# A change to a kernel

A Trainium2 kernel in raw Bass. Each change is traced through the code before it is run; then its result is given, and at the end why.

## The inputs

From the reference program:

~~~python
D_MODEL = 1024
BATCH = 1
SEQ = 256
DEPTH = 2
CHUNK = 64
N_A_LAYERS = DEPTH // 2
N_B_LAYERS = DEPTH - N_A_LAYERS
A_HEADS = 8
A_HEAD_DIM = D_MODEL // A_HEADS
B_HEADS = 16
B_HEAD_DIM = D_MODEL // B_HEADS
LEFT_CHUNKS = 8
BAND = (LEFT_CHUNKS + 1) * CHUNK
REL_MIN = -(CHUNK - 1)
REL_MAX = 256
N_REL = REL_MAX - REL_MIN + 1
ATTN_SCALE = B_HEAD_DIM ** -0.5
N_GROUPS = 4
EXPERTS_PER_GROUP = 8
N_EXPERTS = N_GROUPS * EXPERTS_PER_GROUP
TOP_K = 2
D_EXPERT = 512
MOE_BLOCK = 256
D_PLE = 256
EPS = 1e-6
NEG_INF = -1e30
kernel_name = "yoco_hgrn2_chunkattn_hiermoe"
_drawn_inputs = setup_inputs
def setup_inputs(seed: int = 0) -> dict:
    key = jax.random.key(seed)
    ks = jax.random.split(key, 24)
    f32 = jnp.float32
    D, F, E, G = D_MODEL, D_EXPERT, N_EXPERTS, N_GROUPS
    def nrm(k, shape, scale):
        return jax.random.normal(k, shape, f32) * scale
    def gain(k, shape):
        return 1.0 + 0.05 * jax.random.normal(k, shape, f32)
    return {
        "x": nrm(ks[0], (BATCH, SEQ, D), 1.0),
        "p": nrm(ks[1], (DEPTH, BATCH, SEQ, D_PLE), 1.0),
        "a_w_in": nrm(ks[2], (N_A_LAYERS, D, 4 * D), D ** -0.5),
        "a_lb_logits": nrm(ks[3], (N_A_LAYERS + 1, D), 0.1),
        "a_out_norm": gain(ks[4], (N_A_LAYERS, D)),
        "a_w_o": nrm(ks[5], (N_A_LAYERS, D, D), D ** -0.5),
        "kv_norm": gain(ks[6], (D,)),
        "w_kv": nrm(ks[7], (D, 2 * D), D ** -0.5),
        "b_w_q": nrm(ks[8], (N_B_LAYERS, D, D), D ** -0.5),
        "b_rel_bias": nrm(ks[9], (N_B_LAYERS, B_HEADS, N_REL), 0.5),
        "b_w_o": nrm(ks[10], (N_B_LAYERS, D, D), D ** -0.5),
        "norm_mix": gain(ks[11], (DEPTH, D)),
        "norm_ffn": gain(ks[12], (DEPTH, D)),
        "norm_ple": gain(ks[13], (DEPTH, D)),
        "moe_w_group": nrm(ks[14], (DEPTH, D, G), D ** -0.5),
        "moe_b_group": nrm(ks[15], (DEPTH, G), 0.01),
        "moe_w_expert": nrm(ks[16], (DEPTH, D, E), D ** -0.5),
        "moe_b_expert": nrm(ks[17], (DEPTH, E), 0.01),
        "moe_w_gate": nrm(ks[18], (DEPTH, E, D, F), D ** -0.5),
        "moe_w_up": nrm(ks[19], (DEPTH, E, D, F), D ** -0.5),
        "moe_w_down": nrm(ks[20], (DEPTH, E, F, D), F ** -0.5),
        "ple_w_proj": nrm(ks[21], (DEPTH, D_PLE, D), D_PLE ** -0.5),
        "ple_w_gate": nrm(ks[22], (DEPTH, D, D), D ** -0.5),
        "final_norm": gain(ks[23], (D,)),
    }
def setup_inputs(seed=0):
    import zlib
    import numpy as np
    out = dict(_drawn_inputs(seed))
    spreads = {}
    factors = {'kv_norm': 3.638, 'norm_ple': 3.227, 'moe_b_group': 8.0, 'moe_b_expert': 5.076}
    for name, (base, spread) in spreads.items():
        noise = np.random.default_rng([zlib.crc32(name.encode()), seed]).standard_normal(out[name].shape)
        drawn = base * np.exp(spread * noise) if base else spread * noise
        out[name] = __import__('jax').numpy.asarray(drawn.astype(out[name].dtype))
    for name, factor in factors.items():
        out[name] = (out[name] * factor).astype(out[name].dtype)
    return out
~~~

## The kernel

This version passes the check below. Parts that the changes do not touch are left out, as marked.

~~~python
from contextlib import ExitStack
import concourse.bass as bass
from concourse import mybir
F32 = mybir.dt.float32
F32R = mybir.dt.float32r
I32 = mybir.dt.int32
ALU = mybir.AluOpType
ACT = mybir.ActivationFunctionType
AX = mybir.AxisListType.X
P = 128
D = 1024
SEQ = 256
NT = SEQ // P
NC = D // P
CHUNK = 64
BANK = 512
A_HEADS = 8
HALF_A = A_HEADS // 2
B_HEADS = 16
B_DIM = D // B_HEADS
HALF_B = B_HEADS // 2
ATTN_SCALE = B_DIM ** -0.5
N_REL = 320
D_PLE = 256
GROUPS = 4
PER_GROUP = 8
EXPERTS = GROUPS * PER_GROUP
D_EXPERT = 512
ROUTES = GROUPS + EXPERTS
EPS = 1e-6
MASKED = -1e30
SLOTS = 32
BATCH_E = P // SLOTS
COLS = P // SLOTS
RING = 8
SLOT = NC * BANK
BODY_E = 8
# ... lines 38 to 47 stand in the diff
        self.eng, self.sem, self.base, self.n = eng, sem, base, 0
    def link(self, ins):
        self.n += 1
        ins.then_inc(self.sem, 1)
        self.eng.wait_ge(self.sem, self.base + self.n)
# ... lines 53 to 57 left out
def build(nc, x, p, a_w_in, a_lb_logits, a_out_norm, a_w_o, kv_norm, w_kv, b_w_q, b_rel_bias,
# ... lines 59 to 61 left out
    with ctx:
        def sb(name, shape, dt=F32):
            return ctx.enter_context(nc.sbuf_tensor(name, shape, dt))
        def sem(name):
            return ctx.enter_context(nc.semaphore(name))
        def sems(name):
            return [sem(f"{name}{layer}") for layer in range(2)]
        ring = sb("ring", [P, RING, SLOT])
        xs = sb("xs", [P, NT, D])
# ... lines 71 to 78 stand in the diff
        ones = sb("ones", [P, P])
        causal = sb("causal", [P, P])
# ... lines 81 to 84 left out
        w_route = sb("w_route", [P, 2, NC, ROUTES])
        b_route = sb("b_route", [P, 2, ROUTES])
        gains = sb("gains", [P, 7, NC])
# ... lines 88 to 92 left out
        root = sb("root", [P, NT])
        rstd = sb("rstd", [P, NT])
# ... lines 95 to 98 left out
        def view(at, n):
            return work[:, at:at + n]
# ... lines 101 to 113 left out
        routeT = xs_flat.rearrange("p (c s) -> p c s", c=NC)
# ... lines 115 to 121 left out
        y_sb = view(2176, 1024)
        rank = view(3200, 64).rearrange("p (t e) -> p t e", t=NT)
# ... lines 124 to 129 stand in the diff
        g_max, g_sum, g_w, top1, top2, top_d, top_x, top_s, w_1, w_2 = (
# ... lines 131 to 137 left out
        p_tok = view(4096, 512).rearrange("p (t m) -> p t m", t=NT)
        pT = view(4608, 512).rearrange("p (k s) -> p k s", k=NT)
        sig = view(5120, 1024).rearrange("p (t n) -> p t n", t=NT)
# ... lines 141 to 153 left out
        acc = ctx.enter_context(nc.psum_tensor("acc", [P, NT, D], F32))
        pb = ctx.enter_context(nc.psum_tensor("pb", [P, 4, BANK], F32))
        x_in, small_in, route_in, late_in = sem("x_in"), sem("small_in"), sem("route_in"), sem("late_in")
        p_in = sem("p_in")
        landed = [sem(f"landed{s}") for s in range(RING)]
# ... lines 159 to 165 stand in the diff
        dve_step = sem("dve_step")
# ... lines 167 to 172 stand in the diff
            sem(n) for n in ("exp_done", "kinv_ready", "ktail_ready", "qdec_ready", "v_ready", "og_ready"))
        kt_ps, kt_ready, at_ps, at_ready, kv_ps, st_ready = (
            sem(n) for n in ("kt_ps", "kt_ready", "at_ps", "at_ready", "kv_ps", "st_ready"))
        o_ps, osq_done, oms_ready, oroot_ready, o_ready = (
            sem(n) for n in ("o_ps", "osq_done", "oms_ready", "oroot_ready", "o_ready"))
        ot_ps, ot_ready, added = sem("ot_ps"), sem("ot_ready"), sem("added")
        pt_ps, pt_ready = sem("pt_ps"), sem("pt_ready")
# ... lines 180 to 182 left out
            sems(n) for n in ("pick_ready", "pgt_ps", "pgt_ready", "xg_ps", "xg_ready", "h_ps"))
# ... lines 184 to 191 stand in the diff
        fin_ready = sem("fin_ready")
        def over_d(w):
            return w.rearrange("(p c) n -> p c n", c=NC)
        def over_rows(w):
            return w.rearrange("(c p) n -> p c n", p=P)
# ... lines 197 to 219 stand in the diff
            if src is None:
                return ring[:, s]
            return ring[:, s, 0:src.shape[1] * src.shape[2]].rearrange("p (c n) -> p c n", n=src.shape[2])
        QKV = ((0, 0), (1, 0), (0, 1), (0, 2), (1, 1), (1, 2))
        QKV_BANKS = (0, 2, 0, 2, 0, 0)
        def arrived(eng, key):
            s, value = place[key]
# ... lines 227 to 264 stand in the diff
            return ap.unsqueeze(len(ap.shape)).to_broadcast(list(ap.shape) + [n])
        block = ctx.enter_context(nc.Block())
        @block.sync
        def _(sp):
            def load(key, src):
                sp.dma_start(slot_of(key, src), src).then_inc(landed[place[key][0]], 16)
            def load_expert(layer, i, k):
                e = k // 3
                s = k % RING
                kind = expert_slots(e % BODY_E).index(s)
                if kind < 2:
                    w = (moe_w_gate, moe_w_up)[kind]
                    src = w[layer][i * BODY_E + e].rearrange("(p c) n -> p (c n)", c=NC)
                    dst = ring[:, s, :]
                else:
                    src = moe_w_down[layer][i * BODY_E + e].rearrange("(c p) n -> p c n", p=P)
                    dst = ring[:, s, :].rearrange("p (c n) -> p c n", c=4)
                sp.dma_start(dst, src).then_inc(moe_landed[layer][s], 16)
            def experts(layer, phase, blocks):
                rounds = sp.alloc_register(f"sp_rounds{layer}")
# ... lines 285 to 298 stand in the diff
                            sp.wait_ge(moe_freed[layer], it * BODY_E + (k // 3 + 2))
                            load_expert(layer, i, k + RING)
# ... lines 301 to 333 left out
        def _(pool):
# ... lines 335 to 354 left out
            for la in range(2):
# ... lines 356 to 367 stand in the diff
                act.dma_start(w_route[:, la, :, 0:GROUPS], over_d(moe_w_group[la])).then_inc(route_in, 16)
                act.dma_start(w_route[:, la, :, GROUPS:], over_d(moe_w_expert[la])).then_inc(route_in, 16)
# ... lines 370 to 378 stand in the diff
            norm(0, xs)
            act.wait_ge(lb_ready, 1)
            act.activation(lb[:, 2:4, :], lb[:, 2:4, :], ACT.Exp).then_inc(lbe, 1)
            def gates_f(h):
                for b in range(2):
                    act.wait_ge(pj_ps, 8 * h + b + 1)
                    act.activation(t_key[:, BANK * b:BANK * b + BANK], pb[:, b, :], ACT.Sigmoid).then_inc(sig_done, 1)
# ... lines 386 to 404 stand in the diff
                        act.wait_ge(o_ready, t + 1)
                    act.activation(og_tok[:, t], bank3((3, 0)[t], P), ACT.Silu).then_inc(og_ready, 1)
# ... lines 407 to 414 left out
            def out_squares(h):
                act.wait_ge(ktail_ready, 2)
                for t in range(NT):
                    act.wait_ge(o_ps, 2 * h + t + 1)
                    act.activation(o_sq[:, BANK * t:BANK * t + BANK], pb[:, (3, 0)[t], :],
# ... lines 420 to 455 stand in the diff
                    with act.Fori(0, BODIES) as i:
                        it = r * BODIES + i
                        for b in range(BATCHES):
                            act.wait_ge(pgt_ps[layer], it * BATCHES + (b + 1))
                            act.activation(pick_gT, pb[:, 3, 256:512], ACT.Copy).then_inc(pgt_ready[layer], 1)
                            for e in range(BATCH_E * b, BATCH_E * b + BATCH_E):
# ... lines 462 to 465 left out
                                at = SLOTS * (e % BATCH_E)
                                act.wait_ge(y_ps[layer], it * BODY_E + (e + 1))
                                for g, done in ((0, moe_freed), (1, y_act)):
# ... lines 469 to 477 stand in the diff
                                  ap=[[1, CHUNK], [N_REL, B_HEADS], [1, SEQ]])).then_inc(late_in, 16)
                    act.dma_start(bias[0:CHUNK, :, CHUNK:], bass.AP(tensor=rel.tensor, offset=rel.offset,
                                  ap=[[1, CHUNK], [N_REL, B_HEADS], [1, SEQ - CHUNK]])).then_inc(late_in, 16)
                else:
# ... lines 482 to 502 stand in the diff
                h, kind = QKV[n]
                first = QKV_BANKS[n]
# ... lines 505 to 510 left out
            def exps(n):
# ... lines 512 to 514 left out
                for t, (a, b) in ((1, (0, 256)), (0, (256, 384))):
# ... lines 516 to 547 stand in the diff
            def split(bank, hi, lo, gain=None):
                if gain is None:
                    step.link(dve.tensor_copy(hi, bank))
                    return dve.tensor_tensor(lo, bank, hi.bitcast(F32), ALU.subtract)
                step.link(dve.tensor_tensor(hi, bank, wide(gain, P), ALU.mult))
                for c in range(4):
# ... lines 554 to 571 stand in the diff
            step.link(dve.tensor_tensor(lb[:, 2:4], cols[:, 0:2 * A_HEADS].rearrange("p (r h) -> p r h", r=2),
                                        lb[:, 0].unsqueeze(1).to_broadcast([P, 2, A_HEADS]), ALU.subtract))
# ... lines 574 to 663 left out
            def first_hot(hot, dif, eq, cum):
                step.link(dve.tensor_scalar(eq, dif, 0.0, None, ALU.is_equal))
                m = eq.shape[2]
                for t in range(NT):
                    last = dve.tensor_tensor_scan(cum[:, t], ones[:, 0:m], eq[:, t], 0.0, ALU.mult, ALU.add)
                    step.link(last)
# ... lines 670 to 681 stand in the diff
# ... lines 682 to 724 left out
                with dve.Fori(0, rounds) as r:
# ... lines 726 to 756 left out
# ... lines 757 to 772 stand in the diff
            norm(3, xs)
            transposed(3, G_MIX1)
            dve.wait_ge(qkv_ps, 4)
# ... lines 776 to 816 left out
        def _(pe):
            def inject():
                for t in range(NT):
                    for j in range(2):
                        half = slice(BANK * j, BANK * j + BANK)
                        pe.matmul(acc[:, t, half], ident[:], xs[:, t, half], start=True, stop=True)
# ... lines 823 to 829 stand in the diff
# ... lines 830 to 832 left out
                            else:
# ... lines 834 to 887 stand in the diff
            pe.wait_ge(const_ready, 1)
            pe.wait_ge(small_in, 16 * 6)
            pe.transpose(pb[:, 3, 0:3 * A_HEADS], rows[:], ident[0:3 * A_HEADS, 0:3 * A_HEADS]).then_inc(cols_ps, 1)
# ... lines 891 to 894 left out
                def free(b):
                    if h == 0:
                        pe.wait_ge(ht_ready, 4)
                    else:
                        pe.wait_ge(kt_ready, 3)
# ... lines 900 to 902 left out
                def free(b):
                    if h and b == 0:
                        pe.wait_ge(sig_done, 4)
                    elif h:
                        pe.wait_ge(st_ready, 1)
# ... lines 908 to 911 left out
                def free(t):
                    if h == 0 and t == 0:
                        pe.wait_ge(sig_done, 2)
                    pe.wait_ge(qdec_ready, 2 * h + 1 + (t if h else 0))
# ... lines 916 to 918 left out
                def free(t):
                    if h == 0:
                        pe.wait_ge(qdec_ready, 2)
                    else:
                        pe.wait_ge(o_ready, t + 1)
# ... lines 924 to 984 left out
                def ready(t):
                    pe.wait_ge(o_ready, 2 * h + t + 1)
                    pe.wait_ge(v_ready, 3 + t)
# ... lines 988 to 1006 left out
# ... lines 1007 to 1028 stand in the diff
                pe.matmul(ranks[:, 0:EXPERTS], before[:], chosen[:, 0], start=True, stop=True)
                pe.matmul(ranks[:, EXPERTS:2 * EXPERTS], ones[:], chosen[:, 0], start=True, stop=False)
                pe.matmul(ranks[:, EXPERTS:2 * EXPERTS], before[:], chosen[:, 1], start=False, stop=True)
# ... lines 1032 to 1037 stand in the diff
                    with pe.Fori(0, BODIES) as i:
# ... lines 1039 to 1042 left out
            def experts(layer, it, b):
# ... lines 1044 to 1091 left out
                for t in range(NT):
                    for j in range(2):
                        last = pe.matmul(acc[:, t, BANK * j:BANK * j + BANK], pick_gT[:, P * t:P * t + P],
                                         y_sb[:, BANK * j:BANK * j + BANK], start=False, stop=True,
# ... lines 1096 to 1120 stand in the diff
            inject()
            transposes(3, 3)
# ... lines 1123 to 1129 stand in the diff
            def q_k(n):
# ... lines 1131 to 1168 left out
                def ready(t):
                    pe.wait_ge(oa_ready, 2 * h + 2)
# ... lines 1171 to 1180 left out
            heads(0)
# ... lines 1182 to 1192 stand in the diff
        'b_w_o', 'norm_mix', 'norm_ffn', 'norm_ple', 'moe_w_group', 'moe_b_group', 'moe_w_expert',
# ... lines 1194 to 1213 left out
~~~

## The check

Each version is built for the chip and then run in the instruction-level simulator with its race detector on. The run must end, and the outputs must be finite and agree with the reference within bounds. A version can fail by a data race, a semaphore race, a deadlock, NaN or inf, wrong values, a read of memory that it has not written, or a refusal by the build. The simulator fills memory that was never written with NaN and refuses most reads of bytes that still belong to an earlier tile. The race detector takes semaphore waits and drains, with what follows from them, as order. Queue order serves between TensorE's matmuls and transposes, except in the row-tile case below; on another engine it does not order a compute instruction's write after an earlier compute instruction's read, whatever the distance. It also counts as data races, when nothing orders them, two engines on one PSUM bank and 32-partition quadrant, reads included; two matmuls from different row tiles of one tiling mode into one bank and quadrant; and two Pool instructions in which different Q7 cores both read or both write the same 16 partitions, the cores being counted from each operand's start partition. A wait on an engine's compute instruction covers its earlier compute instructions. Most reads of SBUF or PSUM bytes last written under another tensor's name are refused, padding included.

## Change 1, to the kernel above

~~~diff
--- before.py
+++ after.py
@@ -38,10 +38,14 @@
 BODY_BLOCKS = 3 * BODY_E
 BODIES = EXPERTS // BODY_E
 BATCHES = BODY_E // BATCH_E
-BLOCKS_A, BLOCKS_B, BLOCKS_C = 10, 11, 3
+BLOCKS_A, BLOCKS_B, BLOCKS_C = 11, 11, 2
+PLAIN = (1, 2, 4, 5)
+PROJ = 10
 DENSE_RING = RING - 1
-QUARTERS = 4
-QUARTER = SLOT // QUARTERS
+PIECE = BANK
+PIECES = SLOT // PIECE
+SPLIT_BUFS = 4
+FIRST, REST = range(PIECES // 2), range(PIECES // 2, PIECES)
 (G_MIX0, G_MIX1, G_FFN0, G_FFN1, G_PLE0, G_PLE1, G_KV) = range(7)
 class Count:
     def __init__(self, eng, sem, base=0):
@@ -71,8 +75,8 @@
         hn = sb("hn", [P, NT, NC, P])
         hT_hi = sb("hT_hi", [P, NC, SEQ], F32R)
         hT_lo = sb("hT_lo", [P, NC, SEQ], F32R)
-        w_hi = sb("w_hi", [P, 2, QUARTER], F32R)
-        w_lo = sb("w_lo", [P, 2, QUARTER], F32R)
+        w_hi = sb("w_hi", [P, SPLIT_BUFS, PIECE], F32R)
+        w_lo = sb("w_lo", [P, SPLIT_BUFS, PIECE], F32R)
         ident = sb("ident", [P, P])
         flip = sb("flip", [P, P])
         before = sb("before", [P, P])
@@ -124,6 +128,7 @@
         gate = view(3264, 64).rearrange("p (t e) -> p t e", t=NT)
         rank8 = view(3328, 16).rearrange("p (t e) -> p t e", t=NT)
         gate8 = view(3344, 16).rearrange("p (t e) -> p t e", t=NT)
+        dump = view(0, 2048).rearrange("p (t d) -> p t d", t=NT)
         def pair(at, m):
             return view(at, NT * m).rearrange("p (t m) -> p t m", t=NT)
         logit = pair(3360, ROUTES)
@@ -159,7 +164,7 @@
         moe_landed = [[sem(f"moe_landed{la}_{s}") for s in range(RING)] for la in range(2)]
         moe_freed = sems("moe_freed")
         out_done = sem("out_done")
-        hi_ready, lo_ready, quarter_used = sem("hi_ready"), sem("lo_ready"), sem("quarter_used")
+        hi_ready, lo_ready, piece_used = sem("hi_ready"), sem("lo_ready"), sem("piece_used")
         pool_step, const_ready, zeroed, bias_mask = (
             sem("pool_step"), sem("const_ready"), sem("zeroed"), sem("bias_mask"))
         cols_ps, lb_ready, lbe = sem("cols_ps"), sem("lb_ready"), sem("lbe")
@@ -167,6 +172,7 @@
         sq_done, ms_ready, root_ready, hn_ready = (
             sem("sq_done"), sem("ms_ready"), sem("root_ready"), sem("hn_ready"))
         tr_ps, ht_ready = sem("tr_ps"), sem("ht_ready")
+        rstd_ready, normed, wroute_ready = sem("rstd_ready"), sem("normed"), sem("wroute_ready")
         pj_ps, sig_done, f_ready, ln_done, cum_ready, tail_ready = (
             sem(n) for n in ("pj_ps", "sig_done", "f_ready", "ln_done", "cum_ready", "tail_ready"))
         exp_done, kinv_ready, ktail_ready, qdec_ready, v_ready, og_ready = (
@@ -184,8 +190,8 @@
         silu_done, hid_ready, hidT_ps, hidT_ready, y_ps, y_act, y_dve, scat_done, dve_loop = (
             sems(n) for n in ("silu_done", "hid_ready", "hidT_ps", "hidT_ready", "y_ps", "y_act",
                               "y_dve", "scat_done", "dve_loop"))
-        gate_ps, proj_ps, sig_ready, xs_ready = (
-            sem(n) for n in ("gate_ps", "proj_ps", "sig_ready", "xs_ready"))
+        gate_ps, proj_ps, pp_ready, sig_ready, xs_ready = (
+            sem(n) for n in ("gate_ps", "proj_ps", "pp_ready", "sig_ready", "xs_ready"))
         qkv_ps, qkv_ready, s_ps, s_ready, e_ready, pT_ps, pT_ready, oa_ps, oa_ready = (
             sem(n) for n in ("qkv_ps", "qkv_ready", "s_ps", "s_ready", "e_ready", "pT_ps",
                              "pT_ready", "oa_ps", "oa_ready"))
@@ -197,23 +203,24 @@
         blocks_a = [over_d(a_w_in[0][:, s * D + h * 512:s * D + h * 512 + 512])
                     for h in range(2) for s in (1, 0, 2, 3)]
         blocks_a += [over_rows(a_w_o[0][512 * j:512 * j + 512, :]) for j in range(2)]
-        def embedding(layer):
-            gates = [over_d(ple_w_gate[layer][:, 512 * j:512 * j + 512]) for j in range(2)]
-            return gates + [over_rows(ple_w_proj[layer])]
-        blocks_b = embedding(0)
+        def gate_blocks(layer):
+            return [over_d(ple_w_gate[layer][:, 512 * j:512 * j + 512]) for j in range(2)]
+        blocks_a += [over_rows(ple_w_proj[0])]
+        blocks_b = gate_blocks(0)
         blocks_b += [over_d(b_w_q[0][:, 512 * h:512 * h + 512]) for h in range(2)]
         for h in range(2):
             blocks_b += [over_d(w_kv[:, a + 512 * h:a + 512 * h + 512]) for a in (0, D)]
         blocks_b += [over_rows(b_w_o[0][512 * j:512 * j + 512, :]) for j in range(2)]
-        blocks_c = embedding(1)
+        blocks_b += [over_rows(ple_w_proj[1])]
+        blocks_c = gate_blocks(1)
         assert (len(blocks_a), len(blocks_b), len(blocks_c)) == (BLOCKS_A, BLOCKS_B, BLOCKS_C)
         place, uses, dense = {}, [0] * RING, []
         for phase, blocks in (("a", blocks_a), ("b", blocks_b), ("c", blocks_c)):
             for j in range(len(blocks)):
-                s = (j - len(blocks)) % DENSE_RING
+                s = j % DENSE_RING
                 uses[s] += 1
                 place[phase, j] = s, 16 * uses[s]
-                if phase == "a" or j != 2:
+                if j != PROJ:
                     dense.append((phase, j))
         def slot_of(key, src=None):
             s = place[key][0]
@@ -227,38 +234,37 @@
             eng.wait_ge(landed[s], value)
         def wait_used(eng, phase, j):
             if (phase, j) in dense:
-                eng.wait_ge(lo_ready, QUARTERS * (dense.index((phase, j)) + 1))
+                eng.wait_ge(lo_ready, PIECES * (dense.index((phase, j)) + 1))
             else:
-                eng.wait_ge(proj_ps, 4)
+                eng.wait_ge(proj_ps, 4 if phase == "a" else 8)
         def wait_product(eng, phase, j):
-            last_two = dict(a=BLOCKS_A, b=BLOCKS_B, c=BLOCKS_C + 2)[phase] - 2
-            if j >= last_two:
-                eng.wait_ge(added, (3 if phase == "b" else 1) + j - last_two)
+            if phase != "c" and j >= 8:
+                eng.wait_ge(added, (3 if phase == "b" else 1) + j - 8)
             elif phase == "a":
                 eng.wait_ge(pj_ps, 2 * j + 2)
             elif j < 2:
                 eng.wait_ge(gate_ps, (4 if phase == "c" else 0) + 2 * j + 2)
             else:
-                eng.wait_ge(qkv_ps, 2 * (j - 3) + 2)
-        def high(act, key, quarters):
+                eng.wait_ge(qkv_ps, 2 * (j - 2) + 2)
+        def high(act, key, pieces):
             n = dense.index(key)
             arrived(act, key)
-            for u in quarters:
-                k = QUARTERS * n + u
-                m, v = divmod(k - 2, QUARTERS)
-                if m >= 0 and v < QUARTERS - 1:
-                    act.wait_ge(quarter_used, (QUARTERS - 1) * m + v + 1)
+            for u in pieces:
+                k = PIECES * n + u
+                m, v = divmod(k - SPLIT_BUFS, PIECES)
+                if m >= 0 and v < PIECES - 1:
+                    act.wait_ge(piece_used, (PIECES - 1) * m + v + 1)
                 elif m >= 0:
                     wait_product(act, *dense[m])
-                act.activation(w_hi[:, k % 2], ring[:, place[key][0], QUARTER * u:QUARTER * u + QUARTER],
+                act.activation(w_hi[:, k % SPLIT_BUFS], ring[:, place[key][0], PIECE * u:PIECE * u + PIECE],
                                ACT.Copy).then_inc(hi_ready, 1)
         def low(pool, key):
             n = dense.index(key)
-            for u in range(QUARTERS):
-                k = QUARTERS * n + u
+            for u in range(PIECES):
+                k = PIECES * n + u
                 pool.wait_ge(hi_ready, k + 1)
-                pool.tensor_tensor(w_lo[:, k % 2], ring[:, place[key][0], QUARTER * u:QUARTER * u + QUARTER],
-                                   w_hi[:, k % 2].bitcast(F32), ALU.subtract).then_inc(lo_ready, 1)
+                pool.tensor_tensor(w_lo[:, k % SPLIT_BUFS], ring[:, place[key][0], PIECE * u:PIECE * u + PIECE],
+                                   w_hi[:, k % SPLIT_BUFS].bitcast(F32), ALU.subtract).then_inc(lo_ready, 1)
         def bank3(b, m):
             return pb[:, b, :].rearrange("p (a n) -> p a n", n=m)
         def wide(ap, n):
@@ -285,14 +291,14 @@
                 sp.reg_mov(rounds, 1)
                 with sp.Fori(0, rounds) as r:
                     sp.wait_ge(moe_freed[layer], r * EXPERTS + 1)
-                    for k in range(RING):
-                        if k < DENSE_RING:
-                            wait_used(sp, phase, len(blocks) - DENSE_RING + k)
-                        elif layer == 0:
-                            sp.wait_ge(o_ps, 4)
-                        else:
-                            sp.wait_ge(s_ps, B_HEADS)
-                        load_expert(layer, 0, k)
+                    for j in range(len(blocks) - DENSE_RING, len(blocks)):
+                        wait_used(sp, phase, j)
+                        load_expert(layer, 0, place[phase, j][0])
+                    if layer == 0:
+                        sp.wait_ge(o_ps, 4)
+                    else:
+                        sp.wait_ge(s_ps, B_HEADS)
+                    load_expert(layer, 0, DENSE_RING)
                     with sp.Fori(0, BODIES - 1) as i:
                         it = r * BODIES + i
                         for k in range(BODY_BLOCKS):
@@ -356,12 +362,26 @@
                 pool.memset(more_i[:, la:la + 1], 0).then_inc(moe_freed[la], 1)
             pool.memset(view(1024, 1536), 0.0).then_inc(zeroed, 1)
             pool.memset(view(3584, 1024), 0.0).then_inc(zeroed, 1)
-            for j in range(BLOCKS_A):
-                low(pool, ("a", j))
-            pool.wait_ge(hn_ready, 6)
+            for key in dense[:BLOCKS_A - 1]:
+                low(pool, key)
+            pool.wait_ge(small_in, 16 * 6)
+            pool.wait_ge(route_in, 16 * 8)
+            for la, gain in enumerate((G_FFN0, G_FFN1)):
+                pool.tensor_tensor(w_route[:, la], w_route[:, la], wide(gains[:, gain], ROUTES),
+                                   ALU.mult).then_inc(wroute_ready, 1)
+            def normalise(layer):
+                pool.wait_ge(tr_ps, 4 * (1 + 4 * layer) + 4)
+                pool.wait_ge(rstd_ready, 2 + 3 * layer)
+                for t in range(NT):
+                    pool.tensor_scalar(hn[:, t], hn[:, t], rstd[:, t:t + 1], None, ALU.mult).then_inc(normed, 1)
+            normalise(0)
+            pool.wait_ge(sq_done, 6)
             pool.memset(bias[0:CHUNK, :, 0:CHUNK], MASKED).then_inc(bias_mask, 1)
-            for phase, j in dense[BLOCKS_A:]:
-                low(pool, (phase, j))
+            for key in dense[BLOCKS_A - 1:BLOCKS_A + BLOCKS_B - 2]:
+                low(pool, key)
+            normalise(1)
+            for key in dense[BLOCKS_A + BLOCKS_B - 2:]:
+                low(pool, key)
         @block.scalar
         def _(act):
             for la in range(2):
@@ -370,9 +390,19 @@
                 act.dma_start(b_route[:, la, 0:GROUPS], moe_b_group[la].partition_broadcast(P)).then_inc(route_in, 16)
                 act.dma_start(b_route[:, la, GROUPS:], moe_b_expert[la].partition_broadcast(P)).then_inc(route_in, 16)
             def norm(n, src):
-                for t in range(NT):
-                    act.activation(hn[:, t].rearrange("p c q -> p (c q)"), src[:, t], ACT.Square,
+                squares(src, hn[:].rearrange("p t c q -> p t (c q)"))
+                roots(n)
+            def squares(src, dump, ready=None):
+                for t in range(NT):
+                    if ready:
+                        ready(t)
+                    act.activation(dump[:, t], src[:, t], ACT.Square,
                                    accum_out=ssq[:, t:t + 1]).then_inc(sq_done, 1)
+            def plain(n):
+                act.activation(hn[:, 1], acc[:, 1].rearrange("p (q c) -> p c q", c=NC), ACT.Copy).then_inc(hn_ready, 1)
+                act.wait_ge(hn_ready, 2 * n + 2)
+                squares(hn[:].rearrange("p t c q -> p t (c q)"), dump)
+            def roots(n):
                 act.wait_ge(ms_ready, n + 1)
                 act.activation(root[:], ms[:], ACT.Sqrt).then_inc(root_ready, 1)
             act.wait_ge(x_in, 16)
@@ -386,19 +416,19 @@
             def decay_exps(h):
                 act.wait_ge(f_ready, h + 1)
                 act.activation(t_log, t_key, ACT.Ln).then_inc(ln_done, 1)
-                high(act, ("a", 4 * h + 1), (2, 3))
+                high(act, ("a", 4 * h + 1), REST)
                 act.wait_ge(cum_ready, h + 1)
                 act.activation(t_exp, t_cum, ACT.Exp).then_inc(exp_done, 1)
                 act.activation(k_inv, t_cum, ACT.Exp, scale=-1.0).then_inc(exp_done, 1)
                 act.wait_ge(tail_ready, h + 1)
                 act.activation(t_log, t_log, ACT.Exp).then_inc(exp_done, 1)
             def values(h):
-                high(act, ("a", 4 * h + 3), (0, 1))
+                high(act, ("a", 4 * h + 3), FIRST)
                 for t in range(NT):
                     act.wait_ge(pj_ps, 8 * h + 5 + t)
                     act.activation(v_tok[:, t], pb[:, 1 + t, :], ACT.Copy).then_inc(v_ready, 1)
-                high(act, ("a", 4 * h + 3), (2, 3))
-                high(act, ("a", 4 * h + 4), (0, 1))
+                high(act, ("a", 4 * h + 3), REST)
+                high(act, ("a", 4 * h + 4), FIRST)
                 for t in range(NT):
                     act.wait_ge(pj_ps, 8 * h + 7 + t)
                     if h:
@@ -420,36 +450,47 @@
                                    ACT.Square).then_inc(osq_done, 1)
                 act.wait_ge(oms_ready, h + 1)
                 act.activation(o_small[:, 1], o_small[:, 0], ACT.Sqrt).then_inc(oroot_ready, 1)
-            high(act, ("a", 0), range(QUARTERS))
-            high(act, ("a", 1), (0, 1))
+            high(act, ("a", 0), range(PIECES))
+            high(act, ("a", 1), FIRST)
             gates_f(0)
             decay_exps(0)
-            high(act, ("a", 2), range(QUARTERS))
+            high(act, ("a", 2), range(PIECES))
             values(0)
             keys_tail(0)
-            high(act, ("a", 4), (2, 3))
-            high(act, ("a", 5), (0, 1))
+            high(act, ("a", 4), REST)
+            high(act, ("a", 5), FIRST)
             gates_f(1)
             decay_exps(1)
-            high(act, ("a", 6), (0, 1))
+            high(act, ("a", 6), FIRST)
             out_squares(0)
-            high(act, ("a", 6), (2, 3))
+            high(act, ("a", 6), REST)
             values(1)
             keys_tail(1)
-            high(act, ("a", 8), (2, 3))
-            high(act, ("a", 9), (0, 1))
+            high(act, ("a", 8), REST)
+            high(act, ("a", 9), FIRST)
             out_squares(1)
-            high(act, ("a", 9), (2, 3))
+            high(act, ("a", 9), REST)
+            def projected(layer, j):
+                for t in range(NT):
+                    act.wait_ge(proj_ps, 4 * layer + 2 * j + t + 1)
+                    act.activation(xs[:, t, BANK * j:BANK * j + BANK], pb[:, 2 + t, :], ACT.Copy).then_inc(pp_ready, 1)
             def moe(layer):
                 act.wait_ge(added, 2 * layer + 2)
                 act.dma_start(p_tok, p[layer, 0].rearrange("(t q) m -> q t m", q=P)).then_inc(p_in, 16)
-                norm(1 + 3 * layer, acc)
+                plain(1 + 3 * layer)
+                stage = 1 + 4 * layer
+                for j in range(2):
+                    act.wait_ge(tr_ps, 4 * stage + 2 * j + 2)
+                    act.activation(routeT[:, 4 * j:4 * j + 4, P:2 * P], bank3(2 + j, P), ACT.Copy).then_inc(ht_ready, 1)
+                roots(1 + 3 * layer)
                 act.wait_ge(pt_ps, layer + 1)
-                act.activation(pT.rearrange("p k s -> p (k s)"), pb[:, 0, :], ACT.Copy).then_inc(pt_ready, 1)
+                act.activation(pT.rearrange("p k s -> p (k s)"), pb[:, 1, :], ACT.Copy).then_inc(pt_ready, 1)
                 act.wait_ge(dif_ready[layer], 1)
                 act.activation(g_exp, g_dif, ACT.Exp).then_inc(rexp_done[layer], 1)
+                projected(layer, 0)
                 act.wait_ge(dif_ready[layer], 2)
                 act.activation(top_x, top_d, ACT.Exp).then_inc(rexp_done[layer], 1)
+                projected(layer, 1)
                 act.wait_ge(rounds_ready[layer], 1)
                 rounds = act.value_load(rounds_i[0:1, layer:layer + 1], min_val=1, max_val=8)
                 with act.Fori(0, rounds) as r:
@@ -469,9 +510,10 @@
                                     act.activation(y_sb[at:at + SLOTS, 256 * g:256 * g + 256],
                                                    pb[SLOTS * g:SLOTS * g + SLOTS, 3, 0:256],
                                                    ACT.Copy).then_inc(done[layer], 1)
-                high(act, ("bc"[layer], 0), (0, 1))
+                high(act, ("bc"[layer], 0), FIRST)
                 act.wait_ge(scat_done[layer], rounds * (BODIES * BATCHES))
-                norm(2 + 3 * layer, acc)
+                plain(2 + 3 * layer)
+                roots(2 + 3 * layer)
                 if layer == 0:
                     rel = b_rel_bias[0]
                     act.dma_start(bias[CHUNK:P], bass.AP(tensor=rel.tensor, offset=rel.offset,
@@ -482,21 +524,24 @@
                     act.dma_start(fin_gain, final_norm.partition_broadcast(P)).then_inc(late_in, 16)
             def embed(layer):
                 phase = "bc"[layer]
-                high(act, (phase, 0), (2, 3))
-                high(act, (phase, 1), (0, 1))
+                high(act, (phase, 0), REST)
+                high(act, (phase, 1), FIRST)
                 for j in range(2):
                     for t in range(NT):
                         n = 4 * layer + 2 * j + t
                         act.wait_ge(gate_ps, n + 1)
                         if j:
                             act.wait_ge(xs_ready, n - 1)
-                        act.activation(sig[:, t], pb[:, t, :], ACT.Sigmoid).then_inc(sig_ready, 1)
+                        act.wait_ge(rstd_ready, 3 + 3 * layer)
+                        act.activation(sig[:, t], pb[:, 2 * j + t, :], ACT.Sigmoid,
+                                       scale=rstd[:, t:t + 1]).then_inc(sig_ready, 1)
                     if j == 0:
-                        high(act, (phase, 1), (2, 3))
+                        high(act, (phase, 1), REST)
                 if layer == 0:
-                    high(act, ("b", 3), (0, 1))
-                act.wait_ge(xs_ready, 4 * layer + 4)
-                norm(3 + 3 * layer, xs)
+                    high(act, ("b", 2), FIRST)
+                squares(xs, hn[:].rearrange("p t c q -> p t (c q)"),
+                        lambda t: act.wait_ge(xs_ready, 4 * layer + 3 + t))
+                roots(3 + 3 * layer)
             moe(0)
             embed(0)
             def qkv(n):
@@ -516,32 +561,39 @@
                     last = act.activation(probs[n % 2][:, a:b], score[n % 2][:, a:b], ACT.Exp,
                                           bias=s_neg[:, n, t:t + 1], accum_out=s_sum[:, n, t:t + 1])
                 last.then_inc(e_ready, 1)
-            high(act, ("b", 3), (2, 3))
+            high(act, ("b", 2), REST)
             for n in range(5):
-                high(act, ("b", 4 + n), (0, 1))
+                high(act, ("b", 3 + n), FIRST)
                 qkv(n)
                 if n < 4:
-                    high(act, ("b", 4 + n), (2, 3))
+                    high(act, ("b", 3 + n), REST)
             for n in range(HALF_B):
                 exps(n)
-            high(act, ("b", 8), (2, 3))
-            high(act, ("b", 9), (0, 1))
+            high(act, ("b", 7), REST)
+            high(act, ("b", 8), FIRST)
             qkv(5)
-            high(act, ("b", 9), (2, 3))
-            high(act, ("b", 10), (0, 1))
+            high(act, ("b", 8), REST)
+            high(act, ("b", 9), FIRST)
             for n in range(HALF_B, B_HEADS):
                 exps(n)
-            high(act, ("b", 10), (2, 3))
+            high(act, ("b", 9), REST)
             moe(1)
             embed(1)
         @block.vector
         def _(dve):
             step = Count(dve, dve_step)
-            def norm(n, src, write=True):
+            def mean_square(n):
                 dve.wait_ge(sq_done, 2 * n + 2)
                 dve.tensor_scalar(ms[:], ssq[:], 1.0 / D, EPS, ALU.mult, ALU.add).then_inc(ms_ready, 1)
+            def inverse_root(n):
                 dve.wait_ge(root_ready, n + 1)
-                step.link(dve.reciprocal(rstd[:], root[:]))
+                dve.reciprocal(rstd[:], root[:]).then_inc(rstd_ready, 1)
+                dve.wait_ge(rstd_ready, n + 1)
+            def plain(n):
+                dve.tensor_copy(hn[:, 0], acc[:, 0].rearrange("p (q c) -> p c q", c=NC)).then_inc(hn_ready, 1)
+            def norm(n, src, write=True):
+                mean_square(n)
+                inverse_root(n)
                 for t in range(NT if write else 0):
                     dve.tensor_scalar(hn[:, t], src[:, t].rearrange("p (q c) -> p c q", c=NC),
                                       rstd[:, t:t + 1], None, ALU.mult).then_inc(hn_ready, 1)
@@ -554,18 +606,15 @@
                     last = dve.scalar_tensor_tensor(out=lo[:, c], in0=bank[:, c], scalar=gain[:, c:c + 1],
                                                     in1=hi[:, c].bitcast(F32), op0=ALU.mult, op1=ALU.subtract)
                 return last
-            def transposed(stage, gain, whole=None, swap=False):
+            def transposed(stage, gain, swap=False):
                 for j in range(2):
                     for t in range(NT):
                         dve.wait_ge(tr_ps, 4 * stage + 2 * j + t + 1)
                         to = P * (NT - 1 - t if swap else t)
                         at = slice(4 * j, 4 * j + 4), slice(to, to + P)
                         g = gains[:, gain, 4 * j:4 * j + 4]
-                        if whole is None:
-                            ins = split(bank3(2 * t + j, P), hT_hi[:, at[0], at[1]], hT_lo[:, at[0], at[1]], g)
-                        else:
-                            ins = dve.tensor_tensor(whole[:, at[0], at[1]], bank3(2 * t + j, P), wide(g, P), ALU.mult)
-                        ins.then_inc(ht_ready, 1)
+                        split(bank3(2 * t + j, P), hT_hi[:, at[0], at[1]], hT_lo[:, at[0], at[1]],
+                              g).then_inc(ht_ready, 1)
             dve.wait_ge(cols_ps, 1)
             step.link(dve.tensor_copy(cols[:], pb[:, 3, 0:3 * A_HEADS]))
             step.link(dve.tensor_tensor(lb[:, 0], cols[:, 0:A_HEADS], cols[:, A_HEADS:2 * A_HEADS], ALU.max))
@@ -670,12 +719,21 @@
                 step.link(dve.scalar_tensor_tensor(out=hot, in0=cum, scalar=1.0, in1=eq, op0=ALU.is_equal,
                                                    op1=ALU.mult))
             def moe(layer):
-                norm(1 + 3 * layer, acc)
-                transposed(1 + 4 * layer, (G_FFN0, G_FFN1)[layer], whole=routeT)
+                dve.wait_ge(added, 2 * layer + 2)
+                plain(1 + 3 * layer)
+                stage = 1 + 4 * layer
+                for j in range(2):
+                    dve.wait_ge(tr_ps, 4 * stage + 2 * j + 1)
+                    dve.tensor_copy(routeT[:, 4 * j:4 * j + 4, 0:P], bank3(j, P)).then_inc(ht_ready, 1)
+                mean_square(1 + 3 * layer)
+                inverse_root(1 + 3 * layer)
                 dve.wait_ge(route_in, 16 * 8)
                 dve.wait_ge(lg_ps[layer], 1)
-                step.link(dve.tensor_tensor(logit, pb[:, 0, 0:P].rearrange("p (t m) -> p t m", t=NT)[:, :, 0:ROUTES],
-                                            b_route[:, layer].unsqueeze(1).to_broadcast([P, NT, ROUTES]), ALU.add))
+                for t in range(NT):
+                    last = dve.scalar_tensor_tensor(out=logit[:, t], in0=pb[:, 0, 64 * t:64 * t + ROUTES],
+                                                    scalar=rstd[:, t:t + 1], in1=b_route[:, layer],
+                                                    op0=ALU.mult, op1=ALU.add)
+                step.link(last)
                 lg, le = logit[:, :, 0:GROUPS], logit[:, :, GROUPS:]
                 def spread(v, m):
                     return v.to_broadcast([P, NT, m])
@@ -757,16 +815,18 @@
                     after = Count(dve, dve_loop[layer], (r + 1) * (BODIES * links + 1) - 1)
                     after.link(dve.tensor_scalar(rank, rank, -float(SLOTS), None, ALU.add))
                 dve.wait_ge(scat_done[layer], rounds * (BODIES * BATCHES))
-                norm(2 + 3 * layer, acc)
+                plain(2 + 3 * layer)
                 transposed(2 + 4 * layer, (G_PLE0, G_PLE1)[layer])
+                mean_square(2 + 3 * layer)
+                inverse_root(2 + 3 * layer)
             def embed(layer):
+                dve.wait_ge(pp_ready, 4 * layer + 4)
                 for j in range(2):
                     for t in range(NT):
                         n = 4 * layer + 2 * j + t
+                        half = slice(BANK * j, BANK * j + BANK)
                         dve.wait_ge(sig_ready, n + 1)
-                        dve.wait_ge(proj_ps, n + 1)
-                        step.link(dve.tensor_tensor(sig[:, t], sig[:, t], pb[:, 2 + t, :], ALU.mult))
-                        half = slice(BANK * j, BANK * j + BANK)
+                        step.link(dve.tensor_tensor(sig[:, t], sig[:, t], xs[:, t, half], ALU.mult))
                         dve.tensor_tensor(xs[:, t, half], sig[:, t], acc[:, t, half], ALU.add).then_inc(xs_ready, 1)
             moe(0)
             embed(0)
@@ -823,7 +883,7 @@
             def transposes(stage, n, turn=None, after=None):
                 for j in range(2):
                     for t in range(NT):
-                        pe.wait_ge(hn_ready, 2 * n + t + 1)
+                        pe.wait_ge(hn_ready, 2 * n + (2 if n in PLAIN else t + 1))
                         if after:
                             after(t, j)
                         for c in range(4):
@@ -834,54 +894,51 @@
                                 last = pe.matmul(to, hn[:, t, 4 * j + c], turn[:], start=True, stop=True)
                         last.then_inc(tr_ps, 1)
             def parts(key, u):
-                k = QUARTERS * dense.index(key) + u
+                k = PIECES * dense.index(key) + u
                 pe.wait_ge(lo_ready, k + 1)
-                return ((w_hi[:, k % 2], hT_hi), (w_hi[:, k % 2], hT_lo), (w_lo[:, k % 2], hT_hi))
+                at = k % SPLIT_BUFS
+                return ((w_hi[:, at], hT_hi), (w_hi[:, at], hT_lo), (w_lo[:, at], hT_hi))
             def by_feature(key, banks, free):
                 for b in range(2):
                     free(b)
                 for c in range(NC):
-                    if c % 2 == 0:
-                        three = parts(key, c // 2)
+                    three = parts(key, c)
                     for m in range(4):
-                        at = BANK * (c % 2) + P * m
                         for n, (w, x_t) in enumerate(three):
                             last = pe.matmul(pb[:, banks[m // 2], SEQ * (m % 2):SEQ * (m % 2) + SEQ],
-                                             w[:, at:at + P], x_t[:, c], start=c == 0 and m % 2 == 0 and n == 0,
+                                             w[:, P * m:P * m + P], x_t[:, c],
+                                             start=c == 0 and m % 2 == 0 and n == 0,
                                              stop=c == NC - 1 and n == 2, skip_group_check=True)
                         if c == NC - 1 and m == 1:
                             yield last
-                    if c % 2 and c < NC - 1:
-                        last.then_inc(quarter_used, 1)
+                    if c < NC - 1:
+                        last.then_inc(piece_used, 1)
                 yield last
             def by_token(key, banks, free):
                 for t in range(NT):
                     free(t)
                 for c in range(NC):
-                    if c % 2 == 0:
-                        three = parts(key, c // 2)
+                    three = parts(key, c)
                     for t in range(NT):
-                        at = BANK * (c % 2)
                         for n, (w, x_t) in enumerate(three):
-                            last = pe.matmul(pb[:, banks[t], :], x_t[:, c, P * t:P * t + P], w[:, at:at + BANK],
+                            last = pe.matmul(pb[:, banks[t], :], x_t[:, c, P * t:P * t + P], w,
                                              start=c == 0 and n == 0, stop=c == NC - 1 and n == 2)
                         if c == NC - 1 and t == 0:
                             yield last
-                    if c % 2 and c < NC - 1:
-                        last.then_inc(quarter_used, 1)
+                    if c < NC - 1:
+                        last.then_inc(piece_used, 1)
                 yield last
             def add_mixed(phase, j, h):
                 pe.wait_ge(ot_ready, 2 * h + 2)
-                for c in range(4):
-                    for w, x_t in parts((phase, j), c):
+                for u in range(PIECES):
+                    c, m = divmod(u, 2)
+                    for w, x_t in parts((phase, j), u):
                         for t in range(NT):
-                            for m in range(2):
-                                last = pe.matmul(acc[:, t, BANK * m:BANK * m + BANK],
-                                                 x_t[:, 4 * (h % 2) + c, P * t:P * t + P],
-                                                 w[:, BANK * m:BANK * m + BANK], start=False, stop=True,
-                                                 skip_group_check=True)
-                    if c < 3:
-                        last.then_inc(quarter_used, 1)
+                            last = pe.matmul(acc[:, t, BANK * m:BANK * m + BANK],
+                                             x_t[:, 4 * (h % 2) + c, P * t:P * t + P], w,
+                                             start=False, stop=True, skip_group_check=True)
+                    if u < PIECES - 1:
+                        last.then_inc(piece_used, 1)
                 last.then_inc(added, 1)
             def free_none(b):
                 pass
@@ -1007,22 +1064,34 @@
             turn_mixed(1, a_ready(1), (1, 2))
             add_mixed("a", 9, 1)
             def moe(layer):
-                pe.wait_ge(p_in, 16 * (layer + 1))
-                for k in range(D_PLE // P):
-                    for t in range(NT):
-                        last = pe.transpose(pb[:, 0, SEQ * k + P * t:SEQ * k + P * t + P],
-                                            p_tok[:, t, P * k:P * k + P], ident[:])
-                last.then_inc(pt_ps, 1)
-                pe.wait_ge(pt_ready, layer + 1)
                 stage = 1 + 4 * layer
                 transposes(stage, 1 + 3 * layer)
                 pe.wait_ge(ht_ready, 4 * stage + 4)
-                pe.wait_ge(route_in, 16 * 8)
+                pe.wait_ge(wroute_ready, 2)
                 for t in range(NT):
                     for c in range(NC):
                         last = pe.matmul(pb[:, 0, 64 * t:64 * t + ROUTES], routeT[:, c, P * t:P * t + P],
                                          w_route[:, layer, c], start=c == 0, stop=c == NC - 1)
                 last.then_inc(lg_ps[layer], 1)
+                pe.wait_ge(p_in, 16 * (layer + 1))
+                for k in range(D_PLE // P):
+                    for t in range(NT):
+                        last = pe.transpose(pb[:, 1, SEQ * k + P * t:SEQ * k + P * t + P],
+                                            p_tok[:, t, P * k:P * k + P], ident[:])
+                last.then_inc(pt_ps, 1)
+                pe.wait_ge(pt_ready, layer + 1)
+                key, w_src = (("a", PROJ), blocks_a[PROJ]) if layer == 0 else (("b", PROJ), blocks_b[PROJ])
+                arrived(pe, key)
+                w = slot_of(key, w_src)
+                def embedding_half(j):
+                    for t in range(NT):
+                        if j:
+                            pe.wait_ge(pp_ready, 4 * layer + t + 1)
+                        for k in range(D_PLE // P):
+                            last = pe.matmul(pb[:, 2 + t, :], pT[:, k, P * t:P * t + P],
+                                             w[:, k, BANK * j:BANK * j + BANK], start=k == 0, stop=k == 1)
+                        last.then_inc(proj_ps, 1)
+                embedding_half(0)
                 pe.wait_ge(chosen_ready[layer], 1)
                 pe.wait_ge(const_ready, 6)
                 ranks = pb[:, 1]
@@ -1032,6 +1101,9 @@
                 pe.matmul(ranks[:, 2 * EXPERTS:3 * EXPERTS], ones[:], chosen[:, 0], start=True, stop=False)
                 pe.matmul(ranks[:, 2 * EXPERTS:3 * EXPERTS], ones[:], chosen[:, 1], start=False,
                           stop=True).then_inc(rk_ps[layer], 1)
+                embedding_half(1)
+                pe.wait_ge(pp_ready, 4 * layer + 4)
+                pe.wait_ge(normed, 2 * layer + 2)
                 pe.wait_ge(rounds_ready[layer], 1)
                 rounds = pe.value_load(rounds_i[0:1, layer:layer + 1], min_val=1, max_val=8)
                 with pe.Fori(0, rounds) as r:
@@ -1096,25 +1168,12 @@
                                          skip_group_check=True)
                 last.then_inc(scat_done[layer], 1)
             def embed(layer):
-                phase, blocks = ("b", blocks_b) if layer == 0 else ("c", blocks_c)
                 stage = 2 + 4 * layer
                 transposes(stage, 2 + 3 * layer)
                 pe.wait_ge(ht_ready, 4 * stage + 4)
                 for j in range(2):
-                    def free(t, j=j):
-                        if j:
-                            pe.wait_ge(sig_ready, 4 * layer + t + 1)
-                    for last in by_token((phase, j), (0, 1), free):
+                    for last in by_token(("bc"[layer], j), (2 * j, 2 * j + 1), free_none):
                         last.then_inc(gate_ps, 1)
-                    arrived(pe, (phase, 2))
-                    w = slot_of((phase, 2), blocks[2])
-                    for t in range(NT):
-                        if j:
-                            pe.wait_ge(xs_ready, 4 * layer + t + 1)
-                        for k in range(D_PLE // P):
-                            last = pe.matmul(pb[:, 2 + t, :], pT[:, k, P * t:P * t + P],
-                                             w[:, k, BANK * j:BANK * j + BANK], start=k == 0, stop=k == 1)
-                        last.then_inc(proj_ps, 1)
             moe(0)
             embed(0)
             pe.wait_ge(xs_ready, 4)
@@ -1123,7 +1182,7 @@
             def project_qkv(n, free):
                 kind, first = QKV[n][1], QKV_BANKS[n]
                 project = by_token if kind == 2 else by_feature
-                for last in project(("b", 3 + n), (first, first + 1), free):
+                for last in project(("b", 2 + n), (first, first + 1), free):
                     last.then_inc(qkv_ps, 1)
             def after_evac(count):
                 return lambda b: pe.wait_ge(qkv_ready, count + b)
@@ -1182,11 +1241,11 @@
             pe.wait_ge(s_ready, 8)
             project_qkv(5, free_none)
             turn_mixed(2, b_ready(0), (2, 3))
-            add_mixed("b", 9, 2)
+            add_mixed("b", 8, 2)
             pe.wait_ge(qkv_ready, 12)
             heads(1)
             turn_mixed(3, b_ready(1), (2, 3))
-            add_mixed("b", 10, 3)
+            add_mixed("b", 9, 3)
             moe(1)
             embed(1)
 _INS = ['x', 'p', 'a_w_in', 'a_lb_logits', 'a_out_norm', 'a_w_o', 'kv_norm', 'w_kv', 'b_w_q', 'b_rel_bias',
~~~

### Trace

1. The diff in order.
- Constants: `BLOCKS_A/B/C` 11/11/2, `PLAIN`, `PROJ`; quarters of 1024 in 2 buffers become pieces of 512 in 4.
- `dump` is work[0:2048]. New semaphores: `rstd_ready`, `normed`, `wroute_ready`, `pp_ready`; `piece_used` is renamed.
- The `ple_w_proj` blocks move to a10 and b10; ring slots become `j % DENSE_RING`.
- `wait_used`, `wait_product`, `high`, `low` and the SP expert prologue are rewritten.
- Pool scales `w_route` and normalises `hn` in place.
- ACT: `plain`, `squares`, `roots`, `projected` (into `xs`), a scaled sigmoid.
- DVE: half of `plain`, half of `routeT`, rstd folded into logits, `embed` reading `xs`.
- PE: per-piece projections, reordered `moe`, shorter `embed`.

2. Split buffers. `w_hi` was 2×1024 and is now 4×512, so the bytes are equal. Trip k=4 gives `divmod(0, 8)` = (0,0) and waits `piece_used` 1. At k=11, (0,7) calls `wait_product("a",0)`, which is `pj_ps` 2. At k=12, (1,0) waits `7*1+0+1` = 8. Each block increments `piece_used` seven times (`c < NC - 1`, `u < PIECES - 1`), so the counts agree. Pool's `w_lo` write follows `hi_ready`, which ACT raises only after the same wait. This closes.

3. `wait_product` at the last trips. a8 and a9 give `added` 1 and 2. b0 and b1 give `gate_ps` 2 and 4; b2 to b7 give `qkv_ps` 2 to 12; b8 and b9 give `added` 3 and 4; c0 gives `gate_ps` 6. `project_qkv` uses `("b", 2 + n)` and `add_mixed` uses b8 and b9, in agreement. In `add_mixed`, `divmod(u, 2)` maps a 512-wide piece to row block c and half m of a 1024-wide row, which fits the `over_rows` layout.

4. Do ACT's staged `high` calls now deadlock? FIRST is four pieces in four buffers, formerly two quarters in two. For b0, k=80..83 wait on `piece_used` 68, 69, 70 and `added` 2, all met before layer 0's experts. REST needs PE to consume b0 piece 0, hence Pool's `low` of b0, which stands behind `pool.wait_ge(sq_done, 6)`. ACT raises sq_done to 6 in `plain(2)`, before `embed` issues REST. There is no cycle.

5. Ring slots. a4..a10 occupy 4,5,6,0,1,2,3. The prologue waits for each and loads the expert into `place[phase, j][0]`, then slot 7. a10 waits `proj_ps` 4 and b10 waits 8; both counts are reached before PE's expert loop, so SP does not block on experts. b10 reuses slot 3 after b3. Arrival values come from `uses`, per slot and in order. SP's ordinary dense loads are left out; no printed line ties them to the old numbering.

6. Counts newly raised by two engines in this change: `hn_ready` and `ht_ready`. In `plain`, DVE adds 1 and ACT adds 1. PE waits `2 * n + 2` for n in PLAIN, and ACT waits the same. For n=3, DVE alone raises 7 and 8, after both have reached 6. `ht_ready` is awaited only at `4 * stage + 4` in these stages. No intermediate value is awaited while both engines increment, so no semaphore race follows.

7. `hn` in place. Pool waits `tr_ps` 8 (stage 1 transposed) and `rstd_ready` 2. That reciprocal follows root_ready, ms_ready and `sq_done` 4, so ACT's reads of `hn` in `squares` are finished. PE waits `normed` 2 before the loop. Layer 1 waits `tr_ps` 24, `rstd_ready` 5 and `normed` 4. The rewrite of `hn` by `plain(2)` follows `scat_done`, so it is after PE's gathers and Pool's writes. Pool's operands are SBUF, all starting at partition 0, so the core mapping is the same throughout.

8. `rstd` lifetime. Pool's reads are covered by normed, PE, scat_done, DVE. ACT's sigmoid reads at count 3 or 6; the next reciprocal follows `root_ready` from ACT after those sigmoids. `ms`, `ssq` and `root` alternate through the same handshakes.

9. `dump` over work[0:2048]. Before n=1, ACT has waited `added` 2 and `hn_ready` 4, which cover PE and DVE users of the previous phase. Before n=2 it has `scat_done` and `hn_ready` 6. Does the bias memset collide with `dump`? Pool waits `sq_done` 6, after both dump writes. ACT's bias and `fin_gain` DMAs follow `roots`, whose `ms_ready` comes from DVE after sq_done. Closed whichever part of work they occupy.

10. `w_route`. Pool waits `small_in` 96 and `route_in` 128. Four ACT DMAs per layer make 128. PE waits `wroute_ready` 2, covering both layers, and each is scaled once. The algebra holds: gain folds into the contraction rows, and rstd multiplies each token row before `b_route` is added.

11. PSUM in `moe`. Transposes put (j,t) in bank `2t+j`: DVE reads 0 and 1, ACT reads 2 and 3, with tr_ps offsets 2j+1 and 2j+2. After `ht_ready` all four are free. Logits go to bank 0 (DVE reads), p transposes to bank 1 (ACT reads, `pt_ready`), projections to banks 2 and 3, ranks to bank 1. The second half waits `pp_ready` per t, and the loop starts after `pp_ready` 4L+4. As the Trainium skill's PSUM page states, collisions are by bank and quadrant; no two engines meet in one here. In `plain`, DVE reads acc[:,0] and ACT acc[:,1], separate banks.

12. `xs` holds `routeT` and then the projections. ACT's write waits `proj_ps`, raised by a matmul issued after the logits matmuls; the tensor engine page states that matmuls complete in program order. DVE reads `xs` after `pp_ready` 4L+4, links, then overwrites it. Whether a left-out expert view aliases `xs` is not printed.

13. Circular waits in routing? ACT runs `projected(0)` before `top_x`; PE issues that half before `chosen_ready`. `projected(1)` follows `top_x`, and PE's second half needs only DVE's ranking and ACT's first evacuation. `roots(1)` needs DVE's mean square, which follows the routeT copies. All advance.

14. `embed`. Gate banks (0,1) then (2,3) are free after DVE's `ht_ready`. sig is reused after `xs_ready` n-1: for n=2, value 1. `squares` waits 3 for t=0 and 4 for t=1, when both halves of that t are written. ACT rewrites `hn` after `gate_ps`, so PE's transposes are done. The sigmoid scale is a [P,1] SBUF pointer, which the ScalarE page allows.

15. Forecast: no fault follows from the printed lines. The riskiest access is Pool's in-place write of `hn`, closed by `pool.wait_ge(rstd_ready, 2 + 3 * layer)` with `tr_ps`, and by PE's `normed` wait. The residue is in unprinted lines: SP's dense loads under the new slot numbers, and views over `xs`. A pass is expected.

Verdict before the run: it passes the check (chance of passing: 80 in 100).

### Result

The version passed the check.

## Why change 1 passed

A near version failed with a data race:

~~~text
PsumBankConflict: PSUM bank conflict (core 0): Activation READ(acc) and the earlier DVE READ(acc) both use PSUM bank 0, partitions 0-31, and nothing orders them: the earlier instruction is DVE instruction #135 and engine Activation is only synchronized with DVE instructions through #134.
Prior Instruction I-2068 : DVE TensorCopy wait:S[added]>=2 out=[dt.float32@hn_set:[[2048, 128], [1, 1024]]] in=[dt.float32@acc_set:[[2048, 128], [1, 8], [8, 128]]]  update:S[hn_ready]++1
[cut]
~~~

From that version to this one (the hunks that bear on the fault; 3 others are left out):

~~~diff
--- before.py
+++ after.py
@@ -40,4 +40,5 @@
 BATCHES = BODY_E // BATCH_E
 BLOCKS_A, BLOCKS_B, BLOCKS_C = 11, 11, 2
+PLAIN = (1, 2, 4, 5)
 PROJ = 10
 DENSE_RING = RING - 1
@@ -398,4 +399,8 @@
                     act.activation(dump[:, t], src[:, t], ACT.Square,
                                    accum_out=ssq[:, t:t + 1]).then_inc(sq_done, 1)
+            def plain(n):
+                act.activation(hn[:, 1], acc[:, 1].rearrange("p (q c) -> p c q", c=NC), ACT.Copy).then_inc(hn_ready, 1)
+                act.wait_ge(hn_ready, 2 * n + 2)
+                squares(hn[:].rearrange("p t c q -> p t (c q)"), dump)
             def roots(n):
                 act.wait_ge(ms_ready, n + 1)
@@ -473,5 +478,5 @@
                 act.wait_ge(added, 2 * layer + 2)
                 act.dma_start(p_tok, p[layer, 0].rearrange("(t q) m -> q t m", q=P)).then_inc(p_in, 16)
-                squares(acc, dump)
+                plain(1 + 3 * layer)
                 stage = 1 + 4 * layer
                 for j in range(2):
@@ -508,5 +513,5 @@
                 high(act, ("bc"[layer], 0), FIRST)
                 act.wait_ge(scat_done[layer], rounds * (BODIES * BATCHES))
-                squares(acc, dump)
+                plain(2 + 3 * layer)
                 roots(2 + 3 * layer)
                 if layer == 0:
@@ -586,7 +591,5 @@
                 dve.wait_ge(rstd_ready, n + 1)
             def plain(n):
-                for t in range(NT):
-                    dve.tensor_copy(hn[:, t], acc[:, t].rearrange("p (q c) -> p c q", c=NC)).then_inc(hn_ready, 1)
-                mean_square(n)
+                dve.tensor_copy(hn[:, 0], acc[:, 0].rearrange("p (q c) -> p c q", c=NC)).then_inc(hn_ready, 1)
             def norm(n, src, write=True):
                 mean_square(n)
@@ -879,5 +884,5 @@
                 for j in range(2):
                     for t in range(NT):
-                        pe.wait_ge(hn_ready, 2 * n + t + 1)
+                        pe.wait_ge(hn_ready, 2 * n + (2 if n in PLAIN else t + 1))
                         if after:
                             after(t, j)
~~~

The tightest place is the start of `plain`. On ACT and DVE it opens on the same wait, `added` at `2 * layer + 2` or `scat_done`, so nothing orders the first reads of `acc` by the two engines. `acc` is `[P, NT, D]` in F32: each t takes 4096 bytes, two 2 KiB banks.

The split keeps the engines apart. DVE copies only `acc[:, 0]` and ACT copies only `acc[:, 1]`. ACT then waits `hn_ready` at `2 * n + 2`, which needs both copies, and `squares` reads `hn` in SBUF instead of `acc`. PE waits for the full pair through `(2 if n in PLAIN else t + 1)`, because with two engines adding to `hn_ready` a lower count would not say which half is written.

The near version had DVE copy both t while ACT ran `squares(acc, dump)`. Its message names DVE I-2068, the copy waiting `S[added]>=2`, and an Activation read of `acc` in PSUM bank 0, partitions 0-31. The ACT instruction is not printed; it is likely that `squares(acc, dump)` at t=0.

The rule, one bank and 32-partition quadrant with reads counted, is in the message. The Trainium skill's PSUM page agrees: it measured a collision error on trn2 for a ScalarE read with a VectorE read. This kernel on a chip: not run.

The trace in hindsight. The forecast was right. Step 11 decided it with "DVE reads acc[:,0] and ACT acc[:,1], separate banks"; step 6 has the `hn_ready` wait and step 7 notes that `squares` reads `hn`. Step 15 nevertheless called Pool's write of `hn` the riskiest access.

Step 13 is false in "needs only DVE's ranking and ACT's first evacuation": before `embedding_half(1)` PE also passes `pe.wait_ge(const_ready, 6)`.

Steps 5, 9 and 12 rested partly on left-out lines: SP's dense loads, some views of work, and expert views over `xs`. For the simulator the pass settles those doubts. The other counts recompute, among them `piece_used` 68, 69, 70 and `tr_ps` 8 and 24.

To carry over. When a change splits a PSUM evacuation between ACT and DVE after one common wait, list every read of that tensor by each engine, reductions such as a sum of squares included, and check that unordered reads use different banks or 32-partition quadrants.
